# A change to a kernel

A Trainium2 kernel in Tile. Each change is traced through the code before it is run; then its result is given, and at the end why.

## The inputs

From the reference program:

~~~python
D_MODEL = 1024
BATCH = 1
SEQ = 128
DEPTH = 2
DEC_BATCH = 1
DEC_SEQ = 512
PAST_LEN = 128
GRID_W = 64
MIX_WIDTH = D_MODEL
A_WIDTH = MIX_WIDTH // 2
A_HEADS = 4
A_DV = A_WIDTH // A_HEADS
A_DK = A_DV
QK = A_HEADS * A_DK
CONV_K = 3
DELTA_CHUNK = 64
B_WIDTH = MIX_WIDTH // 4
B_GROUPS = 4
B_GC = B_WIDTH // B_GROUPS
SGU_CHUNK = 128
C_WIDTH = MIX_WIDTH - A_WIDTH - B_WIDTH
POOL_WINDOWS = (2, 4, 8, 16)
C_GC = C_WIDTH // len(POOL_WINDOWS)
IN_SPLITS = (QK, QK, A_WIDTH, A_WIDTH, 2 * A_HEADS, 2 * A_HEADS, B_WIDTH, B_WIDTH, C_WIDTH)
IN_COLS = sum(IN_SPLITS)
FF_HIDDEN = ((8 * D_MODEL // 3 + 255) // 256) * 256
N_MOD = 6
EPS = 1e-6
kernel_name = 'hybrid_delta_sgu_pool_dit_step'
_first_inputs = setup_inputs
_narrow_inputs = setup_inputs
~~~

The reference program's inputs, by name, type and shape:

~~~text
x_prompt: float32 [1, 128, 1024]
x_sample: float32 [1, 512, 1024]
state_delta: float32 [1, 2, 2, 4, 128, 128]
c: float32 [1, 1024]
c_ctx: float32 [1024]
w_in: float32 [2, 1024, 2832]
conv_w: float32 [2, 3, 1536]
a_log: float32 [2, 2, 4]
dt_bias: float32 [2, 2, 4]
delta_norm_g: float32 [2, 128]
sgu_norm_g: float32 [2, 256]
w_spatial: float32 [2, 4, 128, 128]
b_spatial: float32 [2, 4, 128]
w_pool: float32 [2, 4, 64, 64]
pool_scale: float32 [2, 256]
w_out: float32 [2, 1024, 1024]
norm1_g: float32 [2, 1024]
norm2_g: float32 [2, 1024]
w_mod: float32 [2, 1024, 6144]
b_mod: float32 [2, 6144]
w_gu: float32 [2, 1024, 5632]
w_down: float32 [2, 2816, 1024]
norm_f: float32 [1024]
~~~

## The kernel

This version passes the check below. Parts that the changes do not touch are left out, as marked.

~~~python
from contextlib import ExitStack
import numpy as np
import concourse.bass as bass
import concourse.tile as tile
from concourse import mybir
from concourse._compat import with_exitstack
F32 = mybir.dt.float32
F32R = mybir.dt.float32r
I32 = mybir.dt.int32
AF = mybir.ActivationFunctionType
ALU = mybir.AluOpType
AX = mybir.AxisListType
D = 1024
P = 128
NT = 640
NL = 512
KT = D // P
DEPTH = 2
NH = 4
FF = 2816
EPS = 1e-6
NCH = 5
HALF = NT // 2
XW = NT + 2
# ... lines 25 to 27 left out
POUT = 1
PUMPS = {'log0': (0, 0), 'k00': (0, 0), 'q00': (1, 2), 'sgu0': (1, 1), 'z0': (0, 1), 'v10': (1, 1), 'q10': (0, 0), 'v00': (1, 0), 'k10': (0, 1), 'pool0': (1, 0)}
ENG = {"gul11": "a", "kd10": "a", "conv_k01": "a", "conv_v10": "v", "gul00": "v", "mtc10": "v", "pumpmix0": "a", "kd11": "v", "gul01": "v", "mtc01": "a", "conv_q00": "v", "conv_v00": "v", "kd00": "a", "conv_q10": "a", "conv_k00": "v", "conv_q11": "a", "conv_v01": "a", "conv_v11": "a", "gul10": "a", "kn11": "a", "kn01": "a", "msb": "v", "pumpout0": "a", "dec01": "a", "conv_k11": "a", "dec00": "s", "pumpffn0": "a", "mtc11": "v", "mtc00": "a", "kd01": "a"}
# ... lines 31 to 36 stand in the diff
def host_constants():
    f = np.float32
    p = np.arange(P)
    cols = {}
    cols["ones"] = np.ones((P, P), f)
# ... lines 42 to 47 left out
    cols["ident"] = np.eye(P, dtype=f)
# ... lines 49 to 56 left out
    col = np.concatenate([np.sin(cl), np.cos(cl)], -1).astype(f)
# ... lines 58 to 60 left out
    for nm, seg in (("l", GRID_W), ("c", P)):
        for g, win in enumerate(POOL_WINDOWS):
            b = np.zeros((P, P), f)
            for t in range(P):
                s0, pos = t // seg * seg, t % seg
                lo = min(max(pos - win // 2, 0), seg)
# ... lines 67 to 74 left out
    return np.ascontiguousarray(np.concatenate(list(cols.values()), axis=1)), off
CONSTS, CO = host_constants()
@with_exitstack
def tile_hybrid_step(ctx: ExitStack, tc: tile.TileContext,
# ... lines 79 to 84 left out
    const = ctx.enter_context(tc.tile_pool(name="const", bufs=1))
    wp = ctx.enter_context(tc.tile_pool(name="wp", bufs=1))
    hhp = ctx.enter_context(tc.tile_pool(name="hhp", bufs=1))
    sm = ctx.enter_context(tc.tile_pool(name="sm", bufs=1))
    dram = ctx.enter_context(tc.tile_pool(name="dram", bufs=1, space=bass.MemoryType.DRAM))
    ps = ctx.enter_context(tc.tile_pool(name="ps", bufs=1, space=PSUM))
    mark = dbg or (lambda label: None)
    def acc():
        return ps.tile([P, 512], F32, tag="acc", name="acc", bufs=3)
    def dl():
        return ps.tile([P, 512], F32, tag="dl", name="dl", bufs=3)
    def md():
        return ps.tile([P, 512], F32, tag="md", name="md", bufs=2)
    def mm(o, l, r, st, sp, **kw):
        return nc.tensor.matmul(o, lhsT=l, rhs=r, start=st, stop=sp, **kw).ins
    recent = {}
    def tt(o, a, b, op):
        recent["v"] = nc.vector.tensor_tensor(o, a, b, op=op).ins
    def stt(o, a, s, b, op0, op1):
        recent["v"] = nc.vector.scalar_tensor_tensor(o, a, s, b, op0=op0, op1=op1).ins
    def ts(o, a, s1, s2, op0, op1=None):
        if op1 is None:
            recent["v"] = nc.vector.tensor_scalar(o, a, s1, None, op0=op0).ins
        else:
            recent["v"] = nc.vector.tensor_scalar(o, a, s1, s2, op0=op0, op1=op1).ins
# ... lines 110 to 117 left out
    def copy(key, o, i, default):
        if ENG.get(key, default) == "a":
            nc.scalar.copy(o, i)
        else:
            nc.vector.tensor_copy(o, i)
    def act(o, i, f, **kw):
        recent["a"] = nc.scalar.activation(o, i, f, **kw).ins
    class at:
        def __init__(self, key):
            self.n = PRI.get(key, 0)
        def __enter__(self):
            tc.cur_priority -= self.n
        def __exit__(self, *a):
            tc.cur_priority += self.n
    tc.cur_priority += 20000
    def behind(ins, prev):
        if prev is not None:
            tc.add_manual_dep(ins, prev.name, mybir.DependencyInfo(mybir.DependencyClass.NoSync,
                                                                   mybir.DependencyReason.DATA), reason="queue order")
# ... lines 137 to 141 left out
    def in_turn(key, ins):
        behind(ins, recent.get(key))
        recent[key] = ins
    ADD, MUL, SUB = ALU.add, ALU.mult, ALU.subtract
# ... lines 146 to 152 left out
    mod = const.tile([P, DEPTH, 2, 48], F32, name="mod")
    sc1 = const.tile([P, DEPTH, 2, 2, KT], F32, name="sc1")
    one1 = const.tile([P, 1], F32, name="one1")
    O_N1, O_N2, O_CW, O_DN = 16, 32, 48, 120
    bmod = prm2[:, 0:96].rearrange("p (l n) -> p l n", l=DEPTH)
    O_PS, O_SG = 96, 100
    NCST = CO["ident"][0]
    cst = const.tile([P, NCST], F32, name="cst")
    def C(k):
        o, n = CO[k]
        return cst[:, o:o + n]
    ones = C("ones")
# ... lines 165 to 171 stand in the diff
        og = (O_N1 if which == 0 else O_N2) + 8 * l
        for s in range(2):
            stt(sc1[:, l, which, s, k0:k1], mod[:, l, s, o + k0:o + k1], 1.0, prm1[:, og + k0:og + k1], ADD, MUL)
    SIXTHS = [(0, 2), (0, 4), (0, 3), (0, 5), (1, 1), (1, 0), (1, 2), (1, 4), (1, 3), (1, 5)]
    steps = [(l, w * D + c0, k) for l, w in SIXTHS for c0 in (0, 512) for k in range(KT)]
    ps_ = {"i": 0, "j": 0, "ma": None, "wm": {}, "due": None, "at": "mix0"}
    def mod_sums(l, c0, ma):
        t0 = c0 // P
        if ps_["at"] != "ffn0":
            for s in range(2):
                pt = md()
# ... lines 183 to 190 left out
        for s in range(2):
            pt = md()
            nc.vector.transpose(pt, ma[:, s])
            nc.vector.tensor_reduce(ms[:, s], pt.rearrange("p (c n) -> p c n", n=32), op=ADD, axis=AX.X)
        pt = md()
# ... lines 196 to 201 left out
        if c0 in (D + 512, 4 * D + 512):
            mod_scale(l, 0 if c0 < 2 * D else 1)
    def pump(n=1):
        with at("pump"):
            pump_(n)
    def pump_(n):
        for _ in range(n):
# ... lines 209 to 216 left out
                wm = wp.tile([P, 512], F32, tag="wm", name="wm", bufs=WM)
# ... lines 218 to 223 left out
                ps_["ma"] = sm.tile([P, 2, 512], F32, tag="ma", name="ma", bufs=1)
# ... lines 225 to 235 left out
    def pump_to(l, w):
        n = 2 * KT * (SIXTHS.index((l, w)) + 1)
        while ps_["i"] < n:
            pump()
        if ps_["i"] == n and ps_["due"] is not None:
            mod_sums(*ps_["due"])
            ps_["due"] = None
    def wload(parts, kn, n):
        w32 = wp.tile([P, 1024], F32, tag="w32", name="w32", bufs=W32)
        v = w32[:, 0:kn * n].rearrange("p (k n) -> p k n", k=kn)
        for ap, k0, kk in parts:
            with at("load"):
                in_turn("w", nc.sync.dma_start(v[:, k0:k0 + kk, :], ap.rearrange("(k p) n -> p k n", p=P)).ins)
        return v
    def wsplit(v):
        with at("split"):
            return wsplit_(v)
    def wsplit_(v):
        kn, n = v.shape[1:]
        wh = wp.tile([P, 1024], F32R, tag="wH", name="wh", bufs=WHL)
        wl = wp.tile([P, 1024], F32R, tag="wL", name="wl", bufs=WHL)
# ... lines 257 to 262 left out
        wh, wl = (t[:, 0:m].rearrange("p (k n) -> p k n", k=kn) for t in (wh, wl))
# ... lines 264 to 269 left out
    def wblock(parts, kn, n):
        return wsplit(wload(parts, kn, n))
    def hht(name):
        return hhp.tile([P, XW], F32R, tag="hh", name=name, bufs=16)
    def mm3(o, wh, wl, hi, lo, first, last, **kw):
        a = mm(o, wh, hi, first, False, **kw)
        mm(o, wh, lo, False, False, **kw)
        return a, mm(o, wl, hi, False, last, **kw)
    def mmk(o, wb, k, xk, sl):
        hi, lo = xk
        if len(wb) == 1:
            a = mm(o, wb[0][k], hi[:, sl], k == 0, False)
            return a, mm(o, wb[0][k], lo[:, sl], False, k == KT - 1)
        return mm3(o, wb[0][k], wb[1][k], hi[:, sl], lo[:, sl], k == 0, k == KT - 1)
    def gemm_xs(wb, xs, evac, pumps=(1, 1), done=None):
        for half in range(2):
# ... lines 286 to 294 left out
                bt = sm.tile([P, 2], F32, tag="bt", name="bt", bufs=6)[0:o.shape[0], :]
# ... lines 296 to 300 left out
    def gemm_act(wb, ks, xs, evac, n=1):
        wh, wl = wb
        for half in range(2):
            sl = slice(half * HALF, half * HALF + HALF)
            o = acc()[:, 0:HALF]
            for i, k in enumerate(ks):
                hi, lo = xs[i]
                mm3(o, wh[k], wl[k], hi[:, sl], lo[:, sl], i == 0, i == len(ks) - 1)
            evac(o, half)
            pump(n)
    def rsqrt(y, a, t):
        yi = y.bitcast(I32)
        ts(yi, a.bitcast(I32), 1, None, ALU.logical_shift_right)
        ts(yi, yi, -1, 0x5f3759df, MUL, ADD)
        for _ in range(3):
            stt(t, y, -0.5, a, MUL, MUL)
            tt(t, t, y, MUL)
            stt(y, t, 1.5, y, ADD, MUL)
    class Norm:
        def __init__(self, l, which):
            self.l, self.which, self.xs, self.n = l, which, [None] * KT, 0
            self.ss = sm.tile([P, NT], F32, tag="ss", name="ss", bufs=1)
        def shift(self, k):
            l = self.l
            hi, lo = self.xs[k]
            sh = (0 if self.which == 0 else 24) + k
            nc.gpsimd.tensor_copy(hi[:, 0:2], mod[:, l, :, sh])
            nc.gpsimd.tensor_tensor(lo[:, 0:2], mod[:, l, :, sh], hi[:, 0:2], op=SUB)
        def add(self, k, xk, sq, shift=True):
            l, which = self.l, self.which
            hi, lo = hht("xhi"), hht("xlo")
            for a, b, s in FULL:
                col = sc1[:, l, which, s, k:k + 1]
                act(hi[:, 2 + a:2 + b], xk[:, a:b], AF.Copy, scale=col)
                stt(lo[:, 2 + a:2 + b], xk[:, a:b], col, hi[:, 2 + a:2 + b], MUL, SUB)
            self.xs[k] = (hi, lo)
            if shift:
                self.shift(k)
            if sq is not None:
                self.square(k, xk, sq)
# ... lines 341 to 347 left out
        def rstd(self, after=None):
            st = sm.tile([P, 3, NCH], F32, tag="st", name="st", bufs=2)
# ... lines 350 to 358 left out
        def finish(self, after=None):
            r = self.rstd(after)
            rst = sm.tile([P, NT], F32, tag="rst", name="rst", bufs=1)
            tt(self.ss.rearrange("p (c n) -> p c n", c=NCH), ident.unsqueeze(1).to_broadcast([P, NCH, P]),
               r.unsqueeze(2).to_broadcast([P, NCH, P]), MUL)
            for q0, q1 in ((0, 512), (512, NT)):
                pd = dl()
                mm(pd[:, 0:q1 - q0], ones, self.ss[:, q0:q1], True, True)
                nc.scalar.copy(rst[:, q0:q1], pd[:, 0:q1 - q0])
            return rst
    def resid(l, gate, n, xk):
        def f(o, half):
            for a, b, s in SEG[half]:
                stt(xk[:, a:b], o[:, a - half * HALF:b - half * HALF],
                    mod[:, l, s, gate + n:gate + n + 1], xk[:, a:b], MUL, ADD)
        return f
    wsp = tc.alloc_tile_pool(name="wsh", bufs=1, side="right")
    with tc.tile_pool(name="xin", bufs=1) as xp:
# ... lines 377 to 400 left out
            return wp.tile([P, 512], F32, tag="wm", name="wm", bufs=WM)
        def first_w(pool, j, c0, kp=KT):
# ... lines 403 to 408 left out
        def first_mod(ws, c0, pool=None):
            with at("first"):
                first_mod_(ws, c0, pool)
        def first_mod_(ws, c0, pool):
# ... lines 413 to 418 left out
            pt = md()
# ... lines 420 to 426 left out
        for ch in range(NCH):
            xn = xp.tile([P, D], F32, name=f"xn{ch}")
            nc.sync.dma_start(xn, x_sample[0, ch * P:(ch + 1) * P, :] if ch < 4 else x_prompt[0])
            xns.append(xn)
        wsc = [first_w(xp, 0, D)]
        k0b = wblock([(w_in[0, :, C_K:C_K + P], 0, KT)], KT, P)
        wsc.append(first_w(xp, 1, D + 512))
        k1w = wload([(w_in[0, :, C_K + P:C_K + 2 * P], 0, KT)], KT, P)
        lgw = wm_tile()[:, 0:128].rearrange("p (k n) -> p k n", k=KT)
        nc.sync.dma_start(lgw, w_in[0, :, C_L:C_L + 16].rearrange("(k p) n -> p k n", p=P))
        lgb = wsplit(lgw)
        q0w = wload([(w_in[0, :, C_Q:C_Q + P], 0, KT)], KT, P)
        wsh = [first_w(wsp, 0, 0), first_w(wsp, 1, 512, KT - WM + 1)]
        for i, k in enumerate(("ident", "NID", "V0", "V1")):
# ... lines 441 to 449 stand in the diff
        pv = pos[:, o:o + 288].rearrange("p (k c) -> p k c", c=72)
        v = "p k (r w) -> p k r w"
        for ch in range(NCH):
            for kh in range(2):
                pt = dl()
                for j in range(4):
                    k = 4 * kh + j
                    nc.tensor.transpose(pt[:, j * P:(j + 1) * P], xns[ch][:, k * P:(k + 1) * P], ident)
                pt = pt.rearrange("p (k n) -> p k n", k=4)
                dst = xall[:, 4 * kh:4 * kh + 4, ch * P:(ch + 1) * P]
                if ch == 4:
                    nc.scalar.copy(dst, pt)
# ... lines 462 to 480 left out
        sb = sm.tile([P, NT], F32, tag="rst", name="sb", bufs=1)
# ... lines 482 to 484 left out
                sq = xp.tile([P, NT], F32, tag="sq", name="sq", bufs=1)
            else:
                sq = sm.tile([P, 2, 512], F32, tag="ma", name="sq", bufs=1).rearrange("p s n -> p (s n)")[:, 0:NT]
# ... lines 488 to 504 left out
    for l in range(DEPTH):
        xs = nrm.xs
        with ExitStack() as es:
            pa_, pb_ = (es.enter_context(tc.tile_pool(name=f"{t}{l}", bufs=1, reuse_waits="tile")) for t in ("ma", "mb"))
# ... lines 509 to 511 left out
            if l == 0:
                def stay(t, bufs=1):
                    return pb_.tile([P, NT], F32R, tag=t, name=f"e{t}", bufs=bufs)
                keep = {"k": [stay("vn0"), stay("vn1"), stay("dT", 2), stay("dT", 2)], "q": [stay(f"on{i}") for i in range(4)]}
                def kept(w, t, c0):
                    kn, n = w.shape[1:]
                    blocks = ([], [])
                    while len(blocks[0]) < kn:
# ... lines 520 to 522 left out
                        th, tl = (keep[t][j][:, c:c + m * n].rearrange("p (k n) -> p k n", n=n) for j in (i, 2 + i))
# ... lines 524 to 530 left out
                split = recent["v"]
                early = {C_L: (lgb, acc()[0:32, 0:HALF]), C_K: (k0b, acc()[:, 0:HALF]),
                         C_K + P: (k1b, acc()[:, 0:HALF]), C_Q: (q0b, dl()[:, 0:HALF])}
                for cs in ((C_L, C_K), (C_K + P, C_Q)):
                    for k in range(KT):
                        for c0 in cs:
                            mmk(early[c0][1], early[c0][0], k, xs[k], slice(HALF + 2, XW))
                with at("rst"):
                    rst = nrm.finish(split)
                for j in range(2):
                    first_mod(wsh[j], 512 * j)
                for k in range(KT):
# ... lines 543 to 551 stand in the diff
                return (pb_ if tag == "dT" else pa_).tile([P, NT if tag == "dT" else 512], F32, tag=tag, name=name, bufs={"dT": 2, "bw": 2, "spp": 1}[tag])
            def big(name):
                return (pc_ if name in ("qT2", "qT3", "vn2", "vn3") else pb_).tile([P, NT], F32, tag=name, name=name, bufs=1)
# ... lines 555 to 557 left out
            zs = vn[1:2] + qT[0:2] + vn[0:1]
            on = [big(f"on{h}") for h in range(NH)]
            kn = [big(f"kn{h}") for h in range(NH)]
            lt = pb_.tile([P, NCH, 16], F32, name="lt")
            g40 = pb_.tile([P, 40], F32, name="g40")
# ... lines 563 to 566 left out
            def wcol(c0, n):
                return wblock([(w_in[l, :, c0:c0 + n], 0, KT)], KT, n)
            mark(f"logit{l}")
            lgT = cwt("lgT", "raw")
            def ev_log(o, half, bt):
                sl = slice(half * HALF, half * HALF + HALF)
# ... lines 573 to 673 left out
                so = pb_.tile([P, 10], F32, tag="sq", name="sq", bufs=1)
# ... lines 675 to 955 left out
            def ev_act(dst, f):
                def g(o, half, bt):
                    sl = slice(half * HALF, half * HALF + HALF)
                    tt(dst[:, sl], o, rst[:, sl], MUL)
                    for a, b, s in SEG[half]:
                        act(dst[:, a:b], dst[:, a:b], f, bias=bt[:, s:s + 1])
                return g
# ... lines 963 to 968 left out
            yb = [None] * 4
            pl = {"free": []}
            def mixt():
                fr = pl["free"]
                if not fr:
                    for tag in ("MT", "QK"):
                        t = pc_.tile([P, 4, NT], F32R, tag=tag, name=f"mix{tag}", bufs=1)
                        fr += [t[:, i, :] for i in range(4)]
                    for tag in ("Z", "ZT", "SI", "S16", "qT2", "qT3", "vn2", "vn3"):
                        fr.append(pc_.tile([P, NT], F32R, tag=tag, name=f"mix{tag}", bufs=1))
                return fr.pop(0)
            def pool():
# ... lines 981 to 987 stand in the diff
                o0 = CO["Bl0"][0]
                for i in range(2):
# ... lines 990 to 994 left out
                for g in range(4):
                    rows = slice(64 * (g % 2), 64 * (g % 2) + 64)
                    nc.gpsimd.dma_start(bsp[rows, g // 2, :], b_spatial[l, g].partition_broadcast(64))
                    nc.gpsimd.dma_start(wpl[rows, g // 2, rows], w_pool[l, g])
                dT = [sgt("dT", "dT") for _ in range(2)]
                for gp in range(2):
                    for q0, q1 in ((0, 4), (4, 5)):
                        pd = md()
                        for cch in range(q0, q1):
# ... lines 1004 to 1009 left out
                        nc.scalar.copy(dT[gp][:, q0 * P:q1 * P], pd[:, 0:(q1 - q0) * P])
                pl["dT"], pl["wpl"], pl["bsp"] = dT, wpl, bsp
            def branches():
                dT, wpl, bsp = pl["dT"], pl["wpl"], pl["bsp"]
# ... lines 1014 to 1020 stand in the diff
                for i in range(3):
                    w = 512 if i < 2 else 256
                    sq = cwt("vsq", "cv")
                    act(sq[:, 0:w], vg[i][:, 0:w], AF.Square)
                    nc.vector.tensor_reduce(so[:, 0, 8 * i:8 * i + w // 64], sq[:, 0:w].rearrange("p (g n) -> p g n", n=64),
                                            op=ADD, axis=AX.X)
                ts(so[:, 1], so[:, 0], 1.0 / 64, EPS, MUL, ADD)
                rsqrt(so[:, 0], so[:, 1], so[:, 2])
                for i in range(3):
                    w = 512 if i < 2 else 256
                    v3 = vg[i][:, 0:w].rearrange("p (g n) -> p g n", n=64)
                    tt(v3, v3, so[:, 0, 8 * i:8 * i + w // 64].unsqueeze(2).to_broadcast([P, w // 64, 64]), MUL)
# ... lines 1033 to 1035 left out
                pt = md()
                for g in range(NH):
                    nc.tensor.transpose(pt[:, g * P:(g + 1) * P], wn[:, g * P:(g + 1) * P], ident)
# ... lines 1039 to 1045 stand in the diff
                        pd = md()
                        for cch in range(q0, q1):
                            for gg in range(2):
# ... lines 1049 to 1052 left out
                        n = q1 - q0
                        sl = slice(q0 * P, q1 * P)
                        stt(yy[:, sl].rearrange("p (c t) -> p c t", c=n), pd[:, 0:n * P].rearrange("p (c t) -> p c t", c=n),
                            prm2[:, O_SG + 2 * l + gp:O_SG + 2 * l + gp + 1],
                            bsp[:, gp, :].unsqueeze(1).to_broadcast([P, n, P]), MUL, ADD)
# ... lines 1058 to 1064 stand in the diff
                    nc.scalar.copy(hi[:, 0:NT], kT[gp])
                    tt(lo[:, 0:NT], kT[gp], hi[:, 0:NT], SUB)
                    yb[gp] = (hi, lo)
                    hi, lo = mixt(), mixt()
                    for half in range(2):
                        sl = slice(half * HALF, half * HALF + HALF)
                        pd = md()
                        mm(pd[:, 0:HALF], wpl[:, gp, :], dT[gp][:, sl], True, True)
                        col = prm2[:, O_PS + 2 * l + gp:O_PS + 2 * l + gp + 1]
                        act(hi[:, sl], pd[:, 0:HALF], AF.Copy, scale=col)
                        stt(lo[:, sl], pd[:, 0:HALF], col, hi[:, sl], MUL, SUB)
# ... lines 1076 to 1109 left out
            with at(f"pool{l}"):
                pool()
            mark(f"chain1{l}")
            with at(f"chain1{l}"):
                chain(1)
            with at(f"br{l}"):
                branches()
            mark(f"opost0{l}")
            with at(f"opost0{l}"):
                opost(0)
            mark(f"opost1{l}")
# ... lines 1121 to 1244 stand in the diff
_OUTS = [((1, 128, 1024), "float32"), ((1, 512, 1024), "float32"), ((1, 2, 2, 4, 128, 128), "float32")]
def kernel(**inputs):
# ... lines 1247 to 1256 left out
    for name, a in arrays.items():
        args.append(nc.dram_tensor(name, a.shape, _mybir.dt.from_np(a.dtype), kind="ExternalInput").ap())
    for i, (shape, dtype) in enumerate(_OUTS):
        dt = _mybir.dt.from_np(_np.dtype(dtype))
        args.append(nc.dram_tensor(f"out_{i}_dram", shape, dt, kind="ExternalOutput").ap())
# ... lines 1262 to 1265 left out
~~~

## The check

Each version is built for the chip and then run in the instruction-level simulator with its race detector on. The run must end, and the outputs must be finite and agree with the reference within bounds. A version can fail by a data race, a semaphore race, a deadlock, NaN or inf, wrong values, a read of memory that it has not written, or a refusal by the build. The simulator fills memory that was never written with NaN and refuses most reads of bytes that still belong to an earlier tile. Tile gives a tile its slot at its first write; tiles of one tag take their slots in the order in which the code first writes them, while other ready work may be reordered; a deadlock over slots is found when the kernel is built. The race detector takes semaphore waits and drains, with what follows from them, as order. Queue order serves between TensorE's matmuls and transposes, except in the row-tile case below; on another engine it does not order a compute instruction's write after an earlier compute instruction's read, whatever the distance. It also counts as data races, when nothing orders them, two engines on one PSUM bank and 32-partition quadrant, reads included; two matmuls from different row tiles of one tiling mode into one bank and quadrant; and two Pool instructions in which different Q7 cores both read or both write the same 16 partitions, the cores being counted from each operand's start partition. A wait on an engine's compute instruction covers its earlier compute instructions. Most reads of SBUF or PSUM bytes last written under another tensor's name are refused, padding included.

## Change 1, to the kernel above

~~~diff
--- before.py
+++ after.py
@@ -31,6 +31,10 @@
 GW, NB = 3, 2
 PRI = {"first": 1000, "rst": 80, "inverse10": 2000, "queries11": -230, "po": 240, "opost00": 180, "chain00": -220, "keys00": 530, "values00": -420, "br0": 200, "prep01": -170, "split": 70, "opost10": -30, "prep10": 430, "values11": 220, "chain11": 1000, "chain10": 10, "inverse01": 420, "keys10": 200, "evac": -10, "opost11": 50, "chain01": -300, "keys11": -100, "queries10": 130, "kept": -1000, "conv": -70, "br1": 10, "add": -100, "opost01": 100, "prep00": 50, "inverse11": -10, "values10": -30}
 W32, WM, WHL = 2, 3, 2
+PIECES, NPL = (4, 4, 4, 5, 5), (4, 3)
+NACT, NFT, NS = 5, 5, 3
+PPL, PDN, DPUMP = 2, 1, ((0, 1), (0, 0))
+NEED = {"P2": ("g",), "P1": (), "P5": ("S1",), "P6": ("S2",), "P7": ("S3",), "P4": ("u2",), "P3": ("S4",)}
 C_Q, C_K, C_V, C_Z, C_L, C_U, C_VB, C_PP = 0, 512, 1024, 1536, 2048, 2064, 2320, 2576
 SEG = {0: [(0, 320, 0)], 1: [(320, 512, 0), (512, 640, 1)]}
 FULL = [(0, NL, 0), (NL, NT, 1)]
@@ -165,7 +169,6 @@
     rr = {k: const.tile([P, P], F32R, name=f"r_{k}") for k in ("V0", "V1", "NID", "ident")}
     ident = rr["ident"].bitcast(F32)
     quarters = const.tile([P, 32], F32, name="quarters")
-    selr = const.tile([P, 15, P], F32R, name="selr")
     xd = [dram.tile([P, NT], F32, name=f"xd{k}") for k in range(KT)]
     def mod_scale(l, which, k0=0, k1=KT):
         o = 8 if which == 0 else 32
@@ -441,9 +444,6 @@
             nc.vector.tensor_copy(rr[k], ng[:, i * P:(i + 1) * P])
         mark("xload")
         nrm = Norm(0, 0)
-        for j in range(15):
-            nc.gpsimd.tensor_copy(selr[:, j, :].rearrange("p (b i) -> p b i", i=16),
-                                  ident.rearrange("p (b i) -> p b i", i=16)[:, :, j:j + 1].to_broadcast([P, 8, 16]))
         xall = xp.tile([P, KT, NT], F32, name="xall")
         xks = [xall[:, k, :] for k in range(KT)]
         o = CO["row0"][0] - O0
@@ -543,9 +543,13 @@
                     nrm.shift(k)
                 wsp.release()
             pc_ = es.enter_context(tc.tile_pool(name=f"mc{l}", bufs=1, reuse_waits="tile"))
+            selr = pb_.tile([P, 15, P], F32R, name="selr")
+            for j in range(15):
+                nc.gpsimd.tensor_copy(selr[:, j, :].rearrange("p (b i) -> p b i", i=16),
+                                      ident.rearrange("p (b i) -> p b i", i=16)[:, :, j:j + 1].to_broadcast([P, 8, 16]))
             def gemm_in(c0, n, evac, key):
                 wb, done = early.pop(c0, None) or (wcol(c0, n), None)
-                gemm_xs(wb, xs, evac, PUMPS.get(f"{key}{l}", (0, 1)), done)
+                gemm_xs(wb, xs, evac, PUMPS.get(f"{key}{l}", DPUMP[l]), done)
             def cwt(name, tag):
                 return pa_.tile([P, 644], F32, tag=tag, name=name, bufs={"raw": 2, "cv": 1}[tag])
             def sgt(name, tag):
@@ -981,7 +985,7 @@
                 mark(f"pool{l}")
                 pT = on[2:4]
                 for i in range(2):
-                    gemm_xs(wcol(C_PP + i * P, P), xs, ev_act(pT[i], AF.Identity), PUMPS.get(f"pool{l}", (0, 1)))
+                    gemm_xs(wcol(C_PP + i * P, P), xs, ev_act(pT[i], AF.Identity), PUMPS.get(f"pool{l}", DPUMP[l]))
                 pn = zs[1:4]
                 to_nat(pT, lambda cch: pn[cch // 2][:, (cch % 2) * 256:(cch % 2) * 256 + 256])
                 bnd = [sgt("bnd", "bw") for _ in range(2)]
@@ -1014,7 +1018,7 @@
                 mark(f"sgu{l}")
                 vT = kT[0:2]
                 for i in range(2):
-                    gemm_xs(wcol(C_VB + i * P, P), xs, ev_act(vT[i], AF.Gelu_apprx_tanh), PUMPS.get(f"sgu{l}", (0, 1)))
+                    gemm_xs(wcol(C_VB + i * P, P), xs, ev_act(vT[i], AF.Gelu_apprx_tanh), PUMPS.get(f"sgu{l}", DPUMP[l]))
                 vg = qT[0:2] + vn[0:1]
                 to_nat(vT, lambda cch: vg[cch // 2][:, (cch % 2) * 256:(cch % 2) * 256 + 256])
                 so = pb_.tile([P, 3, 20], F32, tag="so", name="so2", bufs=1)
@@ -1039,7 +1043,7 @@
                 nc.scalar.copy(wsT[:, 0:512], pt)
                 uT = kT[0:2]
                 for i in range(2):
-                    gemm_xs(wcol(C_U + i * P, P), xs, ev_act(uT[i], AF.Gelu_apprx_tanh), PUMPS.get(f"sgu{l}", (0, 1)))
+                    gemm_xs(wcol(C_U + i * P, P), xs, ev_act(uT[i], AF.Gelu_apprx_tanh), PUMPS.get(f"sgu{l}", DPUMP[l]))
                 for gp in range(2):
                     yy = cwt("yy", "cv")[:, 0:NT]
                     for q0, q1 in ((0, 4), (4, 5)):
@@ -1058,7 +1062,7 @@
                     tt(uT[gp], yy, uT[gp], MUL)
                 mark(f"z{l}")
                 for h in range(NH):
-                    gemm_xs(wcol(C_Z + h * P, P), xs, ev_act(zs[h], AF.Silu), PUMPS.get(f"z{l}", (0, 1)))
+                    gemm_xs(wcol(C_Z + h * P, P), xs, ev_act(zs[h], AF.Silu), PUMPS.get(f"z{l}", DPUMP[l]))
                 mark(f"ymix{l}")
                 for gp in range(2):
                     hi, lo = mixt(), mixt()
@@ -1121,124 +1125,358 @@
             with at(f"opost1{l}"):
                 opost(1)
         mark(f"out{l}")
-        with tc.tile_pool(name=f"fx{l}", bufs=1, reuse_waits="tile") as xpool, tc.tile_pool(name=f"ft{l}", bufs=1, reuse_waits="tile") as ftp, tc.tile_pool(name=f"ff{l}", bufs=1, reuse_waits="tile") as fp:
+        with ExitStack() as fs:
+            xpool, acp, ftp = (fs.enter_context(tc.tile_pool(name=f"{t}{l}", bufs=1, reuse_waits="tile")) for t in ("fx", "fa", "ft"))
             x = [xpool.tile([P, NT], F32, name=f"x{k}") for k in range(KT)]
             for n in range(KT):
                 nc.scalar.dma_start(x[n], xd[n])
             def ft(name):
-                return ftp.tile([P, NT], F32, tag="ft", name=name, bufs=4)
+                return ftp.tile([P, HALF], F32, tag="ft", name=name, bufs=NFT)
             ps_["at"] = f"out{l}"
             pump_to(l, 2)
             pump_to(l, 4)
-            nrm = Norm(l, 1)
+            ss = sm.tile([P, NT], F32, tag="ss", name="ss", bufs=1)
+            st = sm.tile([P, 3, NCH], F32, tag="st", name="st", bufs=2)
+            PARTS = ((0, 384, ((0, 384, 0),)), (384, NT, ((384, 512, 0), (512, NT, 1))))
+            rsts = [None, None]
+            def out_part(n, wb, q):
+                t0, t1, segs = PARTS[q]
+                o = acc()[:, 0:t1 - t0]
+                wh, wl = wb
+                for i in range(8):
+                    hi, lo = (yb + ya)[i]
+                    a, b = mm3(o, wh[i], wl[i], hi[:, t0:t1], lo[:, t0:t1], i == 0, i == 7)
+                    if i == 0:
+                        behind(a, recent.get("g"))
+                recent["g"] = b
+                for a, b, s in segs:
+                    stt(x[n][:, a:b], o[:, a - t0:b - t0], mod[:, l, s, 16 + n:17 + n], x[n][:, a:b], MUL, ADD)
+                if n == 0:
+                    act(ss[:, t0:t1], x[n][:, t0:t1], AF.Square)
+                else:
+                    sq = xpool.tile([P, 384], F32, tag="sq", name="sq", bufs=2)[:, 0:t1 - t0]
+                    act(sq, x[n][:, t0:t1], AF.Square)
+                    if n < KT - 2:
+                        nc.gpsimd.tensor_tensor(ss[:, t0:t1], ss[:, t0:t1], sq, op=ADD)
+                    else:
+                        tt(ss[:, t0:t1], ss[:, t0:t1], sq, ADD)
+            def stats(q):
+                t0, t1, _ = PARTS[q]
+                c0, c1 = t0 // P, t1 // P
+                pc = md()
+                for ch in range(c0, c1):
+                    mm(pc[:, ch:ch + 1], ss[:, ch * P:(ch + 1) * P], ones[:, 0:1], True, True)
+                ts(st[:, 1, c0:c1], pc[:, c0:c1], 1.0 / D, EPS, MUL, ADD)
+                rsqrt(st[:, 0, c0:c1], st[:, 1, c0:c1], st[:, 2, c0:c1])
+                sv = ss[:, t0:t1]
+                tt(sv.rearrange("p (c n) -> p c n", n=P), ident.unsqueeze(1).to_broadcast([P, c1 - c0, P]),
+                   st[:, 0, c0:c1].unsqueeze(2).to_broadcast([P, c1 - c0, P]), MUL)
+                pd = dl()
+                mm(pd[:, 0:t1 - t0], ones, sv, True, True)
+                rsts[q] = pd
             for n in range(KT):
                 cs = slice(n * P, (n + 1) * P)
                 wb = wblock([(w_out[l, 4 * P:8 * P, cs], 0, 4), (w_out[l, 0:4 * P, cs], 4, 4)], 8, P)
-                gemm_act(wb, range(8), yb + ya, resid(l, 16, n, x[n]), POUT)
-                nrm.add(n, x[n], ft("sq"), shift=False)
-            pump_to(l, 3)
-            for n in range(KT):
-                nrm.shift(n)
-            rst = nrm.finish()
-            xs2 = nrm.xs
+                if n < KT - 2:
+                    for q in range(2):
+                        out_part(n, wb, q)
+                        pump(POUT)
+                elif n == KT - 2:
+                    out_part(n, wb, 0)
+                    pump(POUT)
+                    wbp = wb
+                else:
+                    out_part(n, wb, 0)
+                    pump(POUT)
+                    pump_to(l, 3)
+                    with at("stats"):
+                        stats(0)
+                    out_part(n - 1, wbp, 1)
+                    pump(POUT)
+                    out_part(n, wb, 1)
+                    pump(POUT)
             mark(f"ffn{l}")
             ps_["at"] = f"ffn{l}"
-            pieces = (8, 8, 6)
+            with at("stats"):
+                stats(1)
+            tpool = fs.enter_context(tc.tile_pool(name=f"tq{l}", bufs=1, reuse_waits="tile"))
+            scoped = ExitStack()
+            hp = scoped.enter_context(tc.tile_pool(name=f"hv{l}", bufs=1, reuse_waits="tile"))
+            h = [hp.tile([P, NT], F32, name=f"h{k}") for k in range(KT)]
+            hs = [(hht("hhi"), hht("hlo")) for k in range(KT)]
+            for q in range(2):
+                t0, t1, segs = PARTS[q]
+                for k in range(KT):
+                    hi, lo = hs[k]
+                    sl = slice(t0, t1)
+                    tt(h[k][:, sl], x[k][:, sl], rsts[q][:, 0:t1 - t0], MUL)
+                    for a, b, s in segs:
+                        act(h[k][:, a:b], h[k][:, a:b], AF.Identity, scale=sc1[:, l, 1, s, k:k + 1],
+                            bias=mod[:, l, s, 24 + k:25 + k])
+                    nc.scalar.copy(hi[:, sl], h[k][:, sl])
+                    tt(lo[:, sl], h[k][:, sl], hi[:, sl], SUB)
+            def t_sums(k):
+                a, b = h[k], h[k + 4]
+                f, g = slice(0, HALF), slice(HALF, NT)
+                with at("tsums"):
+                    tt(a[:, f], a[:, g], a[:, f], SUB)
+                    tt(a[:, g], b[:, g], a[:, g], SUB)
+                    tt(b[:, g], b[:, g], a[:, f], SUB)
+                    tt(b[:, f], b[:, f], b[:, g], SUB)
+                    r = []
+                    for t, nm in ((a, "ta"), (b, "tb")):
+                        hi, lo = (tpool.tile([P, NT], F32R, name=f"{nm}{c}{k}") for c in "hl")
+                        nc.scalar.copy(hi, t)
+                        tt(lo, t, hi, SUB)
+                        r.append((hi, lo))
+                return r
+            def pair():
+                return tuple(acp.tile([P, NT], F32R, tag="ac", name=f"a{c}", bufs=2 * NACT) for c in "hl")
+            def acts_out(a, hi, lo, sl):
+                nc.scalar.copy(hi[:, sl], a)
+                tt(lo[:, sl], a, hi[:, sl], SUB)
+            def gu(j):
+                return [(w_gu[l, :, c:c + P], 0, KT) for c in (j * P, FF + j * P)]
+            def unit_plain(j):
+                hi, lo = pair()
+                wbs = [wblock([p_], KT, P) for p_ in gu(j)]
+                for q in range(2):
+                    t0, t1, _ = PARTS[q]
+                    sl = slice(t0, t1)
+                    os_ = [acc()[:, 0:t1 - t0] for _ in range(2)]
+                    first = last = None
+                    for k in range(KT):
+                        for o, wb in zip(os_, wbs):
+                            a, last = mmk(o, wb, k, hs[k], sl)
+                            first = first or a
+                    behind(first, recent.get("g"))
+                    recent["g"] = last
+                    with at("evac"):
+                        ga = xpool.tile([P, 384], F32, tag="sq", name="ga", bufs=2)[:, 0:t1 - t0]
+                        act(ga, os_[0], AF.Silu)
+                        tt(ga, os_[1], ga, MUL)
+                        acts_out(ga, hi, lo, sl)
+                    pump(PPL)
+                return hi, lo
+            class Unit:
+                def __init__(self, j, W):
+                    self.j, self.W = j, W
+                def load(self):
+                    (g, u) = gu(self.j)
+                    self.g = wload([g], KT, P)
+                    w = self.W.tile([P, 1024], F32, tag="wu", name="wu", bufs=2).rearrange("p (k n) -> p k n", k=KT)
+                    with at("load"):
+                        in_turn("w", nc.sync.dma_start(w, u[0].rearrange("(k p) n -> p k n", p=P)).ins)
+                    self.u = w
+                def gsplit(self):
+                    self.gb = wsplit(self.g)
+                def split(self, w):
+                    hi, lo = (self.W.tile([P, 4, P], F32R, tag=f"s{c}", name=f"s{c}", bufs=NS) for c in "hl")
+                    nc.scalar.copy(hi, w)
+                    tt(lo, w, hi, SUB)
+                    return [[t[:, k, :] for k in range(4)] for t in (hi, lo)]
+                def sm(self, a, b, op):
+                    s = self.W.tile([P, 4, P], F32, tag="sv", name="sv", bufs=2)
+                    tt(s, a, b, op)
+                    return s
+                def prep(self, which):
+                    g1, g2, u1, u2 = self.g[:, 0:4], self.g[:, 4:8], self.u[:, 0:4], self.u[:, 4:8]
+                    with at("split"):
+                        if which == "g":
+                            self.gsplit()
+                        elif which == "u2":
+                            self.bu = self.split(u2)
+                        elif which == "S1":
+                            self.s1 = self.sm(u1, u2, ADD)
+                            self.b1 = self.split(self.s1)
+                        elif which == "S2":
+                            self.s2 = self.sm(self.s1, g1, SUB)
+                            self.b2 = self.split(self.s2)
+                        elif which == "S3":
+                            self.b3 = self.split(self.sm(g1, u1, SUB))
+                        elif which == "S4":
+                            tt(self.s2, g2, self.s2, SUB)
+                            self.b4 = self.split(self.s2)
+                def prod(self, o, wb, xs_, sl, st_, end=False):
+                    wh, wl = wb
+                    for k in range(4):
+                        hi, lo = xs_[k]
+                        a, b = mm3(o, wh[k], wl[k], hi[:, sl], lo[:, sl], st_ and k == 0, end and k == 3, skip_group_check=True)
+                        if k == 0:
+                            behind(a, recent.get("g"))
+                    recent["g"] = b
+                def go(self, which):
+                    f, g = slice(0, HALF), slice(HALF, NT)
+                    Ta, Tb = [t[0] for t in T], [t[1] for t in T]
+                    if which == "P2":
+                        self.o2 = acc()[:, 0:HALF]
+                        self.prod(self.o2, [b[4:8] for b in self.gb], hs[4:8], f, True, True)
+                        with at("evac"):
+                            self.ga = ft("ga")
+                            nc.scalar.copy(self.ga, self.o2)
+                    elif which == "P1":
+                        self.o1 = acc()[:, 0:HALF]
+                        self.prod(self.o1, [b[0:4] for b in self.gb], hs[0:4], f, True)
+                        self.acts = pair()
+                        with at("evac"):
+                            tt(self.ga, self.o1, self.ga, ADD)
+                            act(self.ga, self.ga, AF.Silu)
+                    elif which == "P5":
+                        self.o3 = dl()[:, 0:HALF]
+                        self.prod(self.o3, self.b1, Ta, f, True)
+                        with at("evac"):
+                            self.ub = ft("ub")
+                            nc.scalar.copy(self.ub, self.o3)
+                    elif which == "P6":
+                        self.prod(self.o1, self.b2, Tb, g, False)
+                        with at("evac"):
+                            self.gb_ = ft("gb")
+                            nc.scalar.copy(self.gb_, self.o1)
+                    elif which == "P7":
+                        self.prod(self.o1, self.b3, Ta, g, False)
+                        with at("evac"):
+                            tt(self.ub, self.o1, self.ub, ADD)
+                    elif which == "P4":
+                        self.prod(self.o1, self.bu, Tb, f, False, True)
+                        with at("evac"):
+                            tt(self.ga, self.o1, self.ga, MUL)
+                            acts_out(self.ga, *self.acts, f)
+                    elif which == "P3":
+                        self.prod(self.o3, self.b4, hs[4:8], g, False, True)
+                        with at("evac"):
+                            tt(self.gb_, self.gb_, self.o3, ADD)
+                            act(self.gb_, self.gb_, AF.Silu)
+                            tt(self.ub, self.ub, self.gb_, MUL)
+                            acts_out(self.ub, *self.acts, g)
+            def down(fn, acts, n, wb):
+                wh, wl = wb
+                os_ = [acc()[:, 0:HALF] for _ in range(2)]
+                order = [(q, i) for q in range(2) for i in range(fn)]
+                if n == 0:
+                    order = [(q, i) for q in range(2) for i in range(fn - 1)] + [(0, fn - 1), (1, fn - 1)]
+                for q, i in order:
+                    sl = slice(q * HALF, q * HALF + HALF)
+                    hi, lo = acts[i]
+                    a, b = mm3(os_[q], wh[i], wl[i], hi[:, sl], lo[:, sl], i == 0, i == fn - 1)
+                    if (q, i) == order[0]:
+                        behind(a, recent.get("g"))
+                    if i == fn - 1:
+                        with at("resid"):
+                            resid(l, 40, n, x[n])(os_[q], q)
+                        pump(PDN)
+                recent["g"] = b
+            npl = NPL[l]
+            T, W, acts, downs, units = [], None, {}, {}, {}
+            def unit_go(j, which):
+                if j not in units:
+                    units[j] = Unit(j, W)
+                    units[j].load()
+                for w_ in NEED[which]:
+                    units[j].prep(w_)
+                units[j].go(which)
             f0 = 0
-            for pi_, fn in enumerate(pieces):
-                acts = []
-                for j in range(f0, f0 + fn):
-                    ga = ft("ga")
-                    hi = fp.tile([P, NT], F32R, tag="ah", name="ah", bufs=10)
-                    lo = fp.tile([P, NT], F32R, tag="al", name="al", bufs=10)
-                    gemm_xs(wblock([(w_gu[l, :, j * P:(j + 1) * P], 0, KT)], KT, P), xs2, ev_act(ga, AF.Silu))
-                    def evu(o, half, bt):
-                        sl = slice(half * HALF, half * HALF + HALF)
-                        up = fp.tile([P, HALF], F32, tag="up", name="up", bufs=3)
-                        tt(up, o, rst[:, sl], MUL)
-                        for a, b, s in SEG[half]:
-                            stt(ga[:, a:b], up[:, a - half * HALF:b - half * HALF], bt[:, s:s + 1], ga[:, a:b], ADD, MUL)
-                        nc.scalar.copy(hi[:, sl], ga[:, sl])
-                        tt(lo[:, sl], ga[:, sl], hi[:, sl], SUB)
-                    gemm_xs(wblock([(w_gu[l, :, FF + j * P:FF + (j + 1) * P], 0, KT)], KT, P), xs2, evu)
-                    acts.append((hi, lo))
-                last = pi_ == len(pieces) - 1
+            for pi_, fn in enumerate(PIECES):
+                js = list(range(f0, f0 + fn))
+                final = pi_ == len(PIECES) - 1
+                for j in js:
+                    if j >= npl:
+                        continue
+                    acts[j] = unit_plain(j)
+                    if j >= npl - 2:
+                        for _ in range(2):
+                            T.append(t_sums(len(T)))
+                js_ = [j for j in js if j >= npl]
+                if js_ and W is None:
+                    scoped.close()
+                    W = scoped.enter_context(tc.tile_pool(name=f"fw{l}", bufs=1, reuse_waits="tile"))
+                for i, j in enumerate(js_):
+                    nx = js_[i + 1] if i + 1 < len(js_) else None
+                    if i == 0:
+                        unit_go(j, "P2")
+                        unit_go(j, "P1")
+                    unit_go(j, "P5")
+                    unit_go(j, "P6")
+                    if nx:
+                        unit_go(nx, "P2")
+                    unit_go(j, "P7")
+                    if nx:
+                        unit_go(nx, "P1")
+                    for w_ in ("P4", "P3") if nx else ("P3", "P4"):
+                        unit_go(j, w_)
+                    acts[j] = units.pop(j).acts
                 pump_to(l, 5)
-                if last and l + 1 < DEPTH:
+                if final and l + 1 == DEPTH:
+                    break
+                if final:
                     pump_to(l + 1, 1)
                     pump_to(l + 1, 0)
                     nrm = Norm(l + 1, 0)
-                elif last:
-                    mark("final")
-                    nfb = fp.tile([P, D], F32, name="nfb")
-                    nc.gpsimd.dma_start(nfb, norm_f.partition_broadcast(P))
-                    y = fp.tile([P, NCH, D], F32, name="y")
-                    sy = fp.tile([P, NCH, KT], F32, name="sy")
-                    wd = []
-                    def wkeep(n):
-                        src = w_down[l, f0 * P:(f0 + fn) * P, n * P:(n + 1) * P]
-                        if n < 2:
-                            return wblock([(src, 0, fn)], fn, P)
-                        w32 = wp.tile([P, 1024], F32, tag="w32", name="w32", bufs=W32)
-                        nc.sync.dma_start(w32[:, 0:fn * P].rearrange("p (k n) -> p k n", k=fn),
-                                          src.rearrange("(k p) n -> p k n", p=P))
-                        th, tl = hht("dh"), hht("dl")
-                        j = (n - 2) % 3
-                        if j == 0:
-                            wd_x[:] = [fp.tile([P, NT], F32R, tag=t, name=t, bufs=10) for t in ("ah", "al")]
-                        m = 5 * P
-                        xh, xl = (t[:, j * P:(j + 1) * P] for t in wd_x)
-                        nc.scalar.copy(th[:, 0:m], w32[:, 0:m])
-                        nc.scalar.copy(xh, w32[:, m:m + P])
-                        tt(tl[:, 0:m], w32[:, 0:m], th[:, 0:m], SUB)
-                        tt(xl, w32[:, m:m + P], xh, SUB)
-                        return ([t[:, i * P:(i + 1) * P] for i in range(5)] + [x_] for t, x_ in ((th, xh), (tl, xl)))
-                    wd_x = []
-                    for q0, q1 in ((0, 3), (3, NCH)):
-                        for n in range(KT):
-                            cs = slice(n * P, (n + 1) * P)
-                            if q0 == 0:
-                                wd.append(tuple(wkeep(n)))
-                            wh, wl = wd[n]
-                            o = acc()
-                            for i in range(fn):
-                                hi, lo = acts[i]
-                                mm3(o[:, 0:(q1 - q0) * P], wh[i], wl[i], hi[:, q0 * P:q1 * P],
-                                    lo[:, q0 * P:q1 * P], i == 0, i == fn - 1)
-                            for a, b, s in ((q0, min(q1, 4), 0), (4, q1, 1)):
-                                if a < b:
-                                    stt(x[n][:, a * P:b * P], o[:, (a - q0) * P:(b - q0) * P],
-                                        mod[:, l, s, 40 + n:41 + n], x[n][:, a * P:b * P], MUL, ADD)
-                            pt = dl()
-                            for ch in range(q0, q1):
-                                nc.tensor.transpose(pt[:, (ch - q0) * P:(ch - q0 + 1) * P], x[n][:, ch * P:(ch + 1) * P], ident)
-                            for ch in range(q0, q1):
-                                sq = ft("sq")
-                                act(sq[:, 0:P], pt[:, (ch - q0) * P:(ch - q0 + 1) * P], AF.Square, accum_out=sy[:, ch, n:n + 1])
-                            tt(y[:, q0:q1, cs], pt[:, 0:(q1 - q0) * P].rearrange("p (c n) -> p c n", n=P),
-                               nfb[:, cs].unsqueeze(1).to_broadcast([P, q1 - q0, P]), MUL)
-                        st = sm.tile([P, 3, NCH], F32, tag="st", name="st", bufs=2)
-                        r = st[:, 0, q0:q1]
-                        nc.vector.tensor_reduce(st[:, 1, q0:q1], sy[:, q0:q1], op=ADD, axis=AX.X)
-                        ts(st[:, 1, q0:q1], st[:, 1, q0:q1], 1.0 / D, EPS, MUL, ADD)
-                        rsqrt(r, st[:, 1, q0:q1], st[:, 2, q0:q1])
-                        for ch in range(q0, q1):
-                            col = st[:, 0, ch:ch + 1]
-                            if ch % 2:
-                                ts(y[:, ch], y[:, ch], col, None, MUL)
-                            else:
-                                act(y[:, ch], y[:, ch], AF.Copy, scale=col)
-                            (nc.gpsimd if q0 == 0 else nc.sync).dma_start(y_sample[0, ch * P:(ch + 1) * P, :] if ch < 4 else y_prompt[0], y[:, ch])
-                    break
                 for n in range(KT):
                     wb = wblock([(w_down[l, f0 * P:(f0 + fn) * P, n * P:(n + 1) * P], 0, fn)], fn, P)
-                    gemm_act(wb, range(fn), acts, resid(l, 40, n, x[n]))
-                    if last:
-                        nrm.add(n, x[n], ft("sq"))
+                    down(fn, [acts[j] for j in js], n, wb)
+                    if final:
+                        nrm.add(n, x[n], xpool.tile([P, NT], F32, tag="sqn", name="sqn", bufs=1))
                         nc.scalar.dma_start(xd[n], x[n])
                 f0 += fn
             if l + 1 < DEPTH:
                 rst = nrm.finish()
+                scoped.close()
+                continue
+            mark("final")
+            scoped.close()
+            fp = fs.enter_context(tc.tile_pool(name=f"ff{l}", bufs=1, reuse_waits="tile"))
+            nfb = fp.tile([P, D], F32, name="nfb")
+            nc.gpsimd.dma_start(nfb, norm_f.partition_broadcast(P))
+            y = fp.tile([P, NCH, D], F32, name="y")
+            sy = fp.tile([P, NCH, KT], F32, name="sy")
+            wd = []
+            def wkeep(n):
+                src = w_down[l, f0 * P:(f0 + fn) * P, n * P:(n + 1) * P]
+                if n < 2:
+                    return wblock([(src, 0, fn)], fn, P)
+                w32 = wp.tile([P, 1024], F32, tag="w32", name="w32", bufs=W32)
+                nc.sync.dma_start(w32[:, 0:fn * P].rearrange("p (k n) -> p k n", k=fn),
+                                  src.rearrange("(k p) n -> p k n", p=P))
+                th, tl = hht("dh"), hht("dl")
+                m = fn * P
+                nc.scalar.copy(th[:, 0:m], w32[:, 0:m])
+                tt(tl[:, 0:m], w32[:, 0:m], th[:, 0:m], SUB)
+                return ([t[:, i * P:(i + 1) * P] for i in range(fn)] for t in (th, tl))
+            for q0, q1 in ((0, 3), (3, NCH)):
+                for n in range(KT):
+                    cs = slice(n * P, (n + 1) * P)
+                    if q0 == 0:
+                        wd.append(tuple(wkeep(n)))
+                    wh, wl = wd[n]
+                    o = acc()
+                    for i in range(fn):
+                        hi, lo = acts[js[i]]
+                        mm3(o[:, 0:(q1 - q0) * P], wh[i], wl[i], hi[:, q0 * P:q1 * P],
+                            lo[:, q0 * P:q1 * P], i == 0, i == fn - 1)
+                    for a, b, s in ((q0, min(q1, 4), 0), (4, q1, 1)):
+                        if a < b:
+                            stt(x[n][:, a * P:b * P], o[:, (a - q0) * P:(b - q0) * P],
+                                mod[:, l, s, 40 + n:41 + n], x[n][:, a * P:b * P], MUL, ADD)
+                    pt = dl()
+                    for ch in range(q0, q1):
+                        nc.tensor.transpose(pt[:, (ch - q0) * P:(ch - q0 + 1) * P], x[n][:, ch * P:(ch + 1) * P], ident)
+                    for ch in range(q0, q1):
+                        sq = ft("sq")
+                        act(sq[:, 0:P], pt[:, (ch - q0) * P:(ch - q0 + 1) * P], AF.Square, accum_out=sy[:, ch, n:n + 1])
+                    tt(y[:, q0:q1, cs], pt[:, 0:(q1 - q0) * P].rearrange("p (c n) -> p c n", n=P),
+                       nfb[:, cs].unsqueeze(1).to_broadcast([P, q1 - q0, P]), MUL)
+                st = sm.tile([P, 3, NCH], F32, tag="st", name="st", bufs=2)
+                r = st[:, 0, q0:q1]
+                nc.vector.tensor_reduce(st[:, 1, q0:q1], sy[:, q0:q1], op=ADD, axis=AX.X)
+                ts(st[:, 1, q0:q1], st[:, 1, q0:q1], 1.0 / D, EPS, MUL, ADD)
+                rsqrt(r, st[:, 1, q0:q1], st[:, 2, q0:q1])
+                for ch in range(q0, q1):
+                    col = st[:, 0, ch:ch + 1]
+                    if ch % 2:
+                        ts(y[:, ch], y[:, ch], col, None, MUL)
+                    else:
+                        act(y[:, ch], y[:, ch], AF.Copy, scale=col)
+                    (nc.gpsimd if q0 == 0 else nc.sync).dma_start(y_sample[0, ch * P:(ch + 1) * P, :] if ch < 4 else y_prompt[0], y[:, ch])
 _INS = ["x_prompt", "x_sample", "state_delta", "c", "c_ctx", "w_in", "conv_w", "a_log", "dt_bias",
         "delta_norm_g", "sgu_norm_g", "w_spatial", "b_spatial", "w_pool", "pool_scale", "w_out",
         "norm1_g", "norm2_g", "w_mod", "b_mod", "w_gu", "w_down", "norm_f"]
~~~

### Trace

1. Diff in order.
 - Constants: `PIECES`, `NPL`, `NACT`, `NFT`, `NS`, `PPL`, `PDN`, `DPUMP`, `NEED`.
 - `selr` (15·128·4 = 7680 B per partition) moves from pool `const` to `pb_`, and is written once per layer by Pool.
 - Pump defaults become `DPUMP[l]`.
 - The FFN is rewritten. The output projection uses parts of 384 and 256 columns, and statistics are taken per part. Activations `h`/`hs` are normalised before the GEMM. Plain units come first, then seven-product units, then `down`. New pools: `fa`, `tq`, `hv`, `fw`.

2. Piece arithmetic. 4+4+4+5+5 = 22, and 2816/128 = 22. The last piece breaks before `f0 += fn`, so f0 = 17 and rows 17·128 to 22·128 are read; `acts[js[i]]` uses js 17 to 21. The old six-column special case in `wkeep` is gone: m = 640 fits a 642-wide `hht`. Indices agree.

3. Is the seven-product algebra right? Let X be a_f, a_g, b_f, b_g. `t_sums` makes a[f] = a_g−a_f = T1, a[g] = b_g−a_g = T3, b[g] = b_g−T1 = T2, b[f] = b_f−T2 = −T4. Each line reads only values that are still the intended ones: a[f] is replaced first, while a[g] is still original; the second line uses original b[g]; the third uses the new a[f].
 Weights: S1 = u1+u2, S2 = S1−g1, S3 = g1−u1, S4 = g2−S2.
 - o2 = g2·b_f; o1 = g1·a_f; `ga` is their sum, the gate for the first half.
 - o1 += S2·T2, copied to `gb_` (U2). o1 += S3·T3; `ub` = o1 + P5, which is the up value for the second half.
 - o1 += u2·(−T4), the up value for the first half.
 - o3 = P5 + S4·b_g; `gb_` + o3 is the gate for the second half.
 Expanding the last: g1a_f + S2T2 + S1T1 + g2b_g − S2b_g = g1a_f − S2T1 + S1T1 + g2b_g = g1a_f + g1T1 + g2b_g = g1a_g + g2b_g. Correct. The signs close, and the final order `("P3","P4")` for a lone unit changes nothing since o1 and o3 are separate.

4. Are accumulations reopened legally? `st_ and k == 0` is True only for P2, P1 and P5. P6, P7, P4 and P3 issue with start False into a bank whose 320 columns already carry set bits. The Trainium skill's PSUM page says a matmul without `first_mm` adds where the bit is set, that VectorE/ScalarE accesses leave bits alone, and that a synchronised mid-group read is allowed. Each tile has its own bank, so no other `first_mm` clears it. Tile orders `nc.scalar.copy(self.gb_, self.o1)` between P6 and P7. `skip_group_check=True` is forwarded by `mm3` and `mm`.

5. PSUM slots. `acc` has 3. Unit j holds o1; then o2(nx) and o1(nx) appear. Sequence o2_0, o1_0, o2_1, o1_1 (reuses o2_0's slot, freed by the copy to `ga`), o2_2 after unit 0's P4. No wait points forward. `down` takes two acc tiles per n; with n = 0 both groups are open in different banks. `dl`: two `rsts` tiles stay live until `h` is formed, one more remains; o3 comes later. Closed.

6. SBUF slots.
 - `w32`, two: g(j) is read up to S4 in P3, g(nx) takes the second slot, g(j+2) is loaded inside the next trip after P3(j). No other `wload` falls between.
 - `wu`, two: the same pattern.
 - `sv`, two: s1, s2, then S3's temporary takes s1's slot after S2 read it; s2 survives until S4. The next unit's S1 follows P3(j).
 - `sh`/`sl`, three each: consumed product by product.
 - `ft`, five: ga, ub, gb_ plus the next ga make four.
 - `ac`, ten: five pairs, and a following piece waits only for an earlier `down`.
 - `wH`/`wL`, two: `wbp` and n = 7's block are both held at the end of the output projection, exactly two.
 The `in_turn("w")` and `behind` chains follow code order, so they introduce no backward wait.

7. Does `hht` (16) fit? The layer's `xs` are finished in the mixer before `hs` is written. `hs` first writes run hi, lo for k = 0..7, the allocation order. Only columns 0:640 are written, and PARTS, HALF and NT slices never touch 640:642. Layer 0's `nrm.add` takes them again after the last unit; layer 1 uses 12 for n = 2..7.

8. Statistics. `stats(0)` follows part 0 of n = 6 and n = 7, so `ss[:, 0:384]` contains all eight squares: n = 0 writes, 1 to 5 add on Pool, 6 and 7 on VectorE. Part 1 of n = 6 and 7 follows, then `stats(1)` with chunks 3 and 4. `sv` is overwritten only after its `pc` matmuls. `pump_to(l, 3)` and earlier `pump_to(l, 4)` supply shift and scale before `h` uses `mod[..., 24+k]` and `sc1`; `pump_to(l, 5)` precedes every gate at 40+n.

9. Operand rules. `tt(h, x, rsts)`, `tt(ga, os_[1], ga)`, `tt(ub, o1, ub)` each have one PSUM input. Pool's new work reads only SBUF. Outputs into PSUM come only from TensorE, of at most 384 fp32. All operands begin at partition 0.

10. Pool scopes. `fx`, `fa`, `ft`, `tq` sit on `fs`; `hv` is closed before `fw` opens, and `fw` before `ff`. `h` is last read by `t_sums`: layer 0 fills T at j = 2, 3, layer 1 at j = 1, 2, each before `scoped.close()`. Layer 1's unit 3 runs alone in piece 0, `nx` None. Exits are last-in first-out. `selr` is written in each layer before its use in the omitted lines.

11. Space. New layer 0 FFN: x 20480 + sq 3072 + sqn 2560 + ac 25600 + ft 6400 + tq 40960 + fw 24576 = 123648 B. Old layer 1: 20480 + 10240 + 51200 + 3840 + 24736 = 110496, plus 7680 for `selr` then resident = 118176. Growth is 5472 B. With wp 30720 and hhp about 41.1 KB, some 17 KB remain of about 212,800 for `sm` and `const`; visible `sm` is about 9.6 KB and visible `const` about 4 KB, with some `cst` columns in omitted lines. The total cannot be formed; a refusal is possible but not shown.

12. Weighing. No race, stale read, slot cycle or algebra fault was found. The riskiest new access is the continued accumulation into o1 after its partial sums are read; it is closed by `self.prod(self.o1, self.b2, Tb, g, False)` on set bits with Tile's ordering around each read. The remaining risk is the tight SBUF total. The forecast is a pass.

Verdict before the run: it passes the check (chance of passing: 80 in 100).

### Result

The version passed the check. It also gave the right result on a Trainium2 chip.

## Why change 1 passed

A near version deadlocked:

~~~text
DeadlockException: Deadlock detected!
Tile tah0_5640 (needed by I-5642, InstTensorCopy from kernel.py::1229) is waiting for a slot of tag 'tah0' (without tag= or offset=, a tile's tag is its name) of pool 'tq0' (bufs=1); all of that tag's slots are held by tah0_5628.
Tile tbh0_5644 (needed by I-5646, InstTensorCopy from kernel.py::1229) is waiting for a slot of tag 'tbh0' (without tag= or offset=, a tile's tag is its name) of pool 'tq0' (bufs=1); all of that tag's slots are held by tbh0_5632.
[cut]
~~~

From that version to this one (the hunks that bear on the fault; 5 others are left out):

~~~diff
--- before.py
+++ after.py
@@ -1383,5 +1384,6 @@
                     acts[j] = unit_plain(j)
                     if j >= npl - 2:
-                        T += [t_sums(len(T)) for _ in range(2)]
+                        for _ in range(2):
+                            T.append(t_sums(len(T)))
                 js_ = [j for j in js if j >= npl]
                 if js_ and W is None:
~~~

A place that breaks easily is the filling of `T`, whose length is also the index and part of the tile name. The passing code runs `for _ in range(2):` with `T.append(t_sums(len(T)))`, so `len(T)` grows between calls. Layer 0 passes k = 0, 1 at j = 2 and k = 2, 3 at j = 3. Each call names its own tiles through `name=f"{nm}{c}{k}"`, and `tq` has one slot per name.

The near version has `T += [t_sums(len(T)) for _ in range(2)]`. `T` is extended only after the whole list is built, so both calls get k = 0. The message fits: `tah0_5640`, first written by a tensor copy, waits for the slot held by `tah0_5628`; `tbh0_5644` waits behind `tbh0_5632` in the same way.

The first tile is released only after its last read in the seven-product units. Those products read `T[0]` and `T[1]` together and are chained by `behind`, so the release likely depends on the second tile that is waiting. The rule, one slot per tag and a name serving as tag, is in the message.

Had slots been free, the same `h[0]` and `h[4]` would have been transformed twice and k = 1 skipped (not run).

The trace in hindsight. The forecast was right. Steps 3 to 6 carried the verdict, closing algebra, accumulation and slots, but no step ran `len(T)` through the two calls per trip. Step 10 stops at "layer 0 fills T at j = 2, 3" and never derives k = 0, 1, 2, 3 or the distinct `tq` names, which is the place where the near version deadlocked.

Step 3 is too narrow in "for a lone unit": `("P3", "P4")` applies whenever `nx` is None, so to the last seven-product unit of every piece that has one, for example unit 7 of layer 0 after units 4, 5 and 6. Its conclusion stands.

Step 11 rested on left-out lines; its printed sums recount correctly (123648, 118176, 5472), and the result settles that doubt: the build found room.

To carry over. When a change derives tile names from a growing list's length in a pool with `bufs=1`, evaluate that length for each call: a comprehension sees the list before it is extended, so two live tiles can get one name and need the same single slot.
